# Moving most of the first norm's scale-and-shift from ScalarE and GpSimd to VectorE, with separate ready semaphores and later table stores

A Trainium2 kernel in raw Bass, reviewed for correctness before it was run.

## The reference

~~~python
import math
import jax, jax.numpy as jnp
from jax import lax
import numpy as np
D_MODEL = 1024
BATCH = 1
SEQ = 2048
DEPTH = 1
CHUNK = 64
CONV_CH = 512
CONV_HEADS = 8
CONV_WIDTH = 31
SSM_CH = 512
SSM_GROUP_CH = 16
SSM_GROUPS = SSM_CH // SSM_GROUP_CH
SSM_STATE = 64
D_MIX = CONV_CH + SSM_CH
D_IN = 2 * CONV_CH + SSM_CH
N_EXPERTS = 64
TOP_K = 8
N_ROUTE_GROUPS = 8
TOPK_ROUTE_GROUPS = 4
D_EXPERT = 256
ROUTED_SCALE = 2.5
MOE_BLOCK = 128
NORM_EPS = 1e-6
kernel_name = 'hymba_conformer_s5_moe_block'
def rms_norm(x, g):
    xf = x.astype(jnp.float32)
    y = xf * lax.rsqrt(jnp.mean(xf * xf, axis=-1, keepdims=True) + NORM_EPS)
    return (y * g.astype(jnp.float32)).astype(x.dtype)
def swiglu(x, w_gate, w_up, w_down):
    return (jax.nn.silu(x @ w_gate) * (x @ w_up)) @ w_down
def conv_module(v, conv_w, conv_b, ln_g, ln_b):
    y = lax.conv_general_dilated(v, conv_w, window_strides=(1,), padding=[(CONV_WIDTH - 1, 0)],
                                 dimension_numbers=('NWC', 'WIO', 'NWC'),
                                 feature_group_count=CONV_CH) + conv_b
    yf = y.astype(jnp.float32)
    mu = jnp.mean(yf, axis=-1, keepdims=True)
    var = jnp.mean(jnp.square(yf - mu), axis=-1, keepdims=True)
    yn = (yf - mu) * lax.rsqrt(var + NORM_EPS) * ln_g.astype(jnp.float32) + ln_b.astype(jnp.float32)
    return jax.nn.silu(yn).astype(v.dtype)
def _complex_affine_combine(e1, e2):
    a1r, a1i, b1r, b1i = e1
    a2r, a2i, b2r, b2i = e2
    ar = a2r * a1r - a2i * a1i
    ai = a2r * a1i + a2i * a1r
    br = a2r * b1r - a2i * b1i + b2r
    bi = a2r * b1i + a2i * b1r + b2i
    return (ar, ai, br, bi)
def s5_layer(u, a_re, a_im, log_dt, b_re, b_im, c_re, c_im, d_skip, w_glu, b_glu):
    bsz, seq, _ = u.shape
    f32 = jnp.float32
    uf = u.astype(f32).reshape(bsz, seq, SSM_GROUPS, SSM_GROUP_CH)
    ar = a_re.astype(f32)
    ai = a_im.astype(f32)
    dt = jnp.exp(log_dt.astype(f32))[:, None]
    mag = jnp.exp(ar * dt)
    lr = mag * jnp.cos(ai * dt)
    li = mag * jnp.sin(ai * dt)
    den = ar * ar + ai * ai
    nr = lr - 1.0
    kr = (nr * ar + li * ai) / den
    ki = (li * ar - nr * ai) / den
    br_ = b_re.astype(f32)
    bi_ = b_im.astype(f32)
    bbr = kr[..., None] * br_ - ki[..., None] * bi_
    bbi = kr[..., None] * bi_ + ki[..., None] * br_
    bu_r = jnp.einsum('blgh,gph->blgp', uf, bbr)
    bu_i = jnp.einsum('blgh,gph->blgp', uf, bbi)
    lam_r = jnp.broadcast_to(lr, bu_r.shape)
    lam_i = jnp.broadcast_to(li, bu_i.shape)
    _, _, s_r, s_i = lax.associative_scan(_complex_affine_combine, (lam_r, lam_i, bu_r, bu_i), axis=1)
    y = (jnp.einsum('blgp,ghp->blgh', s_r, c_re.astype(f32))
         - jnp.einsum('blgp,ghp->blgh', s_i, c_im.astype(f32))
         + d_skip.astype(f32).reshape(SSM_GROUPS, SSM_GROUP_CH) * uf)
    g = jax.nn.gelu(y.reshape(bsz, seq, SSM_CH))
    out = g * jax.nn.sigmoid(g @ w_glu.astype(f32) + b_glu.astype(f32))
    return out.astype(u.dtype)
def dropless_experts(hf, gate_w, top_idx, we_gate, we_up, we_down):
    n_tok, d = hf.shape
    n_assign = n_tok * TOP_K
    flat_e = top_idx.reshape(-1).astype(jnp.int32)
    flat_t = jnp.repeat(jnp.arange(n_tok, dtype=jnp.int32), TOP_K)
    flat_w = gate_w.reshape(-1).astype(hf.dtype)
    order = jnp.argsort(flat_e)
    sorted_e = flat_e[order]
    counts = jnp.bincount(flat_e, length=N_EXPERTS).astype(jnp.int32)
    padded = (counts + MOE_BLOCK - 1) // MOE_BLOCK * MOE_BLOCK
    starts = jnp.cumsum(counts) - counts
    pends = jnp.cumsum(padded)
    pstarts = pends - padded
    dest = pstarts[sorted_e] + jnp.arange(n_assign, dtype=jnp.int32) - starts[sorted_e]
    n_blocks = (n_assign + N_EXPERTS * (MOE_BLOCK - 1) + MOE_BLOCK - 1) // MOE_BLOCK
    n_rows = n_blocks * MOE_BLOCK
    row_tok = jnp.full((n_rows,), n_tok, jnp.int32).at[dest].set(flat_t[order])
    row_w = jnp.zeros((n_rows,), hf.dtype).at[dest].set(flat_w[order])
    block_e = jnp.minimum(
        jnp.searchsorted(pends, jnp.arange(n_blocks, dtype=jnp.int32) * MOE_BLOCK, side='right'),
        N_EXPERTS - 1).astype(jnp.int32)
    x_pad = jnp.concatenate([hf, jnp.zeros((1, d), hf.dtype)], axis=0)
    def block_fn(args):
        tok, w, e = args
        return swiglu(x_pad[tok], we_gate[e], we_up[e], we_down[e]) * w[:, None]
    ys = lax.map(block_fn, (row_tok.reshape(n_blocks, MOE_BLOCK), row_w.reshape(n_blocks, MOE_BLOCK), block_e))
    out = jnp.zeros((n_tok + 1, d), hf.dtype).at[row_tok].add(ys.reshape(n_rows, d))
    return out[:n_tok]
def moe_ffn(h, w_router, b_router, we_gate, we_up, we_down, ws_gate, ws_up, ws_down):
    bsz, seq, d = h.shape
    n_tok = bsz * seq
    hf = h.reshape(n_tok, d)
    scores = jax.nn.sigmoid(hf.astype(jnp.float32) @ w_router.astype(jnp.float32))
    biased = scores + b_router.astype(jnp.float32)
    grp = biased.reshape(n_tok, N_ROUTE_GROUPS, N_EXPERTS // N_ROUTE_GROUPS)
    grp_score = lax.top_k(grp, 2)[0].sum(-1)
    _, top_grp = lax.top_k(grp_score, TOPK_ROUTE_GROUPS)
    grp_mask = jax.nn.one_hot(top_grp, N_ROUTE_GROUPS, dtype=jnp.float32).sum(1) > 0
    exp_mask = jnp.repeat(grp_mask, N_EXPERTS // N_ROUTE_GROUPS, axis=1)
    _, top_idx = lax.top_k(jnp.where(exp_mask, biased, -jnp.inf), TOP_K)
    sel = jnp.take_along_axis(scores, top_idx, axis=1)
    gate_w = sel / (sel.sum(-1, keepdims=True) + 1e-20) * ROUTED_SCALE
    routed = dropless_experts(hf, gate_w, top_idx, we_gate, we_up, we_down)
    shared = swiglu(hf, ws_gate, ws_up, ws_down)
    return (routed + shared).reshape(bsz, seq, d)
def setup_inputs(seed: int = 0) -> dict:
    key = jax.random.key(seed)
    ks = iter(jax.random.split(key, 40))
    f32 = jnp.float32
    def nrm(shape, scale):
        return jax.random.normal(next(ks), shape, f32) * scale
    def gain(shape):
        return 1.0 + nrm(shape, 0.05)
    L = DEPTH
    G, P, H = SSM_GROUPS, SSM_STATE, SSM_GROUP_CH
    inp = {}
    inp['x'] = nrm((BATCH, SEQ, D_MODEL), 1.0)
    inp['c'] = nrm((BATCH, D_MODEL), 1.0)
    inp['w_ada'] = nrm((L, D_MODEL, 6 * D_MODEL), D_MODEL ** -0.5)
    inp['b_ada'] = nrm((L, 6 * D_MODEL), 0.02)
    inp['g_pre_mix'] = gain((L, D_MODEL))
    inp['g_post_mix'] = gain((L, D_MODEL))
    inp['w_in'] = nrm((L, D_MODEL, D_IN), D_MODEL ** -0.5)
    inp['conv_w'] = nrm((L, CONV_WIDTH, 1, CONV_CH), CONV_WIDTH ** -0.5)
    inp['conv_b'] = nrm((L, CONV_CH), 0.02)
    inp['conv_ln_g'] = gain((L, CONV_CH))
    inp['conv_ln_b'] = nrm((L, CONV_CH), 0.02)
    inp['ssm_a_re'] = -0.5 + nrm((L, G, P), 0.01)
    inp['ssm_a_im'] = jnp.broadcast_to(jnp.pi * jnp.arange(P, dtype=f32), (L, G, P)) + nrm((L, G, P), 0.01)
    inp['ssm_log_dt'] = jax.random.uniform(next(ks), (L, G), f32, minval=math.log(0.001), maxval=math.log(0.1))
    inp['ssm_b_re'] = nrm((L, G, P, H), (2 * H) ** -0.5)
    inp['ssm_b_im'] = nrm((L, G, P, H), (2 * H) ** -0.5)
    inp['ssm_c_re'] = nrm((L, G, H, P), (2 * P) ** -0.5)
    inp['ssm_c_im'] = nrm((L, G, H, P), (2 * P) ** -0.5)
    inp['ssm_d'] = nrm((L, SSM_CH), 1.0)
    inp['ssm_w_glu'] = nrm((L, SSM_CH, SSM_CH), SSM_CH ** -0.5)
    inp['ssm_b_glu'] = nrm((L, SSM_CH), 0.02)
    inp['g_out_conv'] = gain((L, CONV_CH))
    inp['g_out_ssm'] = gain((L, SSM_CH))
    inp['w_out'] = nrm((L, D_MIX, D_MODEL), D_MIX ** -0.5)
    inp['g_pre_ffn'] = gain((L, D_MODEL))
    inp['g_post_ffn'] = gain((L, D_MODEL))
    inp['w_router'] = nrm((L, D_MODEL, N_EXPERTS), D_MODEL ** -0.5)
    inp['b_router'] = nrm((L, N_EXPERTS), 0.01)
    inp['we_gate'] = nrm((L, N_EXPERTS, D_MODEL, D_EXPERT), D_MODEL ** -0.5)
    inp['we_up'] = nrm((L, N_EXPERTS, D_MODEL, D_EXPERT), D_MODEL ** -0.5)
    inp['we_down'] = nrm((L, N_EXPERTS, D_EXPERT, D_MODEL), D_EXPERT ** -0.5)
    inp['ws_gate'] = nrm((L, D_MODEL, D_EXPERT), D_MODEL ** -0.5)
    inp['ws_up'] = nrm((L, D_MODEL, D_EXPERT), D_MODEL ** -0.5)
    inp['ws_down'] = nrm((L, D_EXPERT, D_MODEL), D_EXPERT ** -0.5)
    return inp
def reference(x, c, w_ada, b_ada, g_pre_mix, g_post_mix, w_in, conv_w, conv_b, conv_ln_g, conv_ln_b,
              ssm_a_re, ssm_a_im, ssm_log_dt, ssm_b_re, ssm_b_im, ssm_c_re, ssm_c_im, ssm_d,
              ssm_w_glu, ssm_b_glu, g_out_conv, g_out_ssm, w_out, g_pre_ffn, g_post_ffn,
              w_router, b_router, we_gate, we_up, we_down, ws_gate, ws_up, ws_down):
    for l in range(DEPTH):
        mod = jax.nn.silu(c) @ w_ada[l] + b_ada[l]
        sh_m, sc_m, gt_m, sh_f, sc_f, gt_f = [m[:, None, :] for m in jnp.split(mod, 6, axis=-1)]
        h = rms_norm(x, g_pre_mix[l]) * (1.0 + sc_m) + sh_m
        z = h @ w_in[l]
        z_val = z[..., :CONV_CH]
        z_gate = z[..., CONV_CH:2 * CONV_CH]
        z_ssm = z[..., 2 * CONV_CH:]
        a_out = conv_module(z_val * jax.nn.sigmoid(z_gate), conv_w[l], conv_b[l], conv_ln_g[l], conv_ln_b[l])
        b_out = s5_layer(z_ssm, ssm_a_re[l], ssm_a_im[l], ssm_log_dt[l], ssm_b_re[l], ssm_b_im[l],
                         ssm_c_re[l], ssm_c_im[l], ssm_d[l], ssm_w_glu[l], ssm_b_glu[l])
        mixed = jnp.concatenate([rms_norm(a_out, g_out_conv[l]), rms_norm(b_out, g_out_ssm[l])], axis=-1)
        o = mixed @ w_out[l]
        x = x + gt_m * rms_norm(o, g_post_mix[l])
        h = rms_norm(x, g_pre_ffn[l]) * (1.0 + sc_f) + sh_f
        y = moe_ffn(h, w_router[l], b_router[l], we_gate[l], we_up[l], we_down[l],
                    ws_gate[l], ws_up[l], ws_down[l])
        x = x + gt_f * rms_norm(y, g_post_ffn[l])
    return x
_drawn_inputs = setup_inputs
def setup_inputs(seed=0):
    import zlib
    import numpy as np
    out = dict(_drawn_inputs(seed))
    spreads = {}
    factors = {'ssm_a_re': 5.791, 'ssm_b_glu': 2.85}
    for name, (base, spread) in spreads.items():
        noise = np.random.default_rng([zlib.crc32(name.encode()), seed]).standard_normal(out[name].shape)
        drawn = base * np.exp(spread * noise) if base else spread * noise
        out[name] = __import__('jax').numpy.asarray(drawn.astype(out[name].dtype))
    for name, factor in factors.items():
        out[name] = (out[name] * factor).astype(out[name].dtype)
    return out
~~~

## The kernel before

This version passed the check below.

Parts that the change does not touch are left out, as marked.

~~~python
from contextlib import ExitStack
import numpy as np
import concourse.bass as bass
from concourse import mybir
ALU = mybir.AluOpType
ACT = mybir.ActivationFunctionType
AX = mybir.AxisListType
F32 = mybir.dt.float32
F32R = mybir.dt.float32r
BF16 = mybir.dt.bfloat16
I32 = mybir.dt.int32
U32 = mybir.dt.uint32
P = 128
T, D = 2048, 1024
KD = D // P
NH = 2
HT = T // NH
TPH = HT // P
NT = T // P
CC = 512
CT = CC // P
TAPS = 31
PAD = TAPS - 1
CH = TPH
NC = HT // CH
G, HG, S = 32, 16, 64
NPR = G // 2
E, TOPK, NG, TOPG = 64, 8, 8, 4
DE = 256
FE = DE // P
BLK = 128
NB = (T * TOPK + E * (BLK - 1)) // BLK + 1
NB += NB % 2
NROW = NB + 2
NCOL = NB + 4
EPS = 1e-6
AREA = 50104
BIG = 1e30
WG = 2 * KD * DE
WSLOT = WG + FE * D
NGC = 4
GC = WG // NGC
WC = WSLOT // 3
class Chain:
    def __init__(self, eng, sem):
        self.eng, self.sem, self.n = eng, sem, 0
    def add(self, ins):
        ins.then_inc(self.sem, 1)
        self.n += 1
        return self.n
    def sync(self):
# ... lines 52 to 58 left out
def build(nc, A, out):
    ctx = ExitStack()
    with ctx:
        def sb(name, shape, dt=F32):
            return ctx.enter_context(nc.sbuf_tensor(name, shape, dt))
        def sem(name):
            return ctx.enter_context(nc.semaphore(name))
        def dram(name, shape, dt=F32):
            return nc.dram_tensor(name, shape, dt).ap()
        mod_d = dram("mod_d", [6, D])
        tab_d = dram("tab_d", [P, 12288])
        et_d = dram("et_d", [P, 4096])
        mix_d = dram("mix_d", [NT, P, KD, P])
# ... lines 72 to 76 left out
        with nc.sbuf_tensor("arena", [P, AREA], F32) as arena:
            pass
        with ExitStack() as low:
            raw = low.enter_context(nc.sbuf_tensor("raw", [P, 2 * WSLOT], F32))
            whi = low.enter_context(nc.sbuf_tensor("whi", [P, 2 * WSLOT], F32R))
            wlo = low.enter_context(nc.sbuf_tensor("wlo", [P, 2 * WSLOT], F32R))
            with nc.sbuf_tensor("ws_raw", [P, WC], F32) as ws_raw:
                pass
            xhi, xlo = (low.enter_context(nc.sbuf_tensor(n, [P, D], F32R)) for n in ("xhi", "xlo"))
            hhi, hlo = (low.enter_context(nc.sbuf_tensor(n, [P, DE], F32R)) for n in ("hhi", "hlo"))
# ... lines 87 to 97 left out
        tabs = cut(8192)
        vacc = cut(4216 + 4096)
        wio = cut(4096)
        xbr = cut(3072)
        work = cut(3904)
        hT = big0.rearrange("p (k t) -> p k t", k=KD)
        U = us.rearrange("p (g j h) -> p g j h", g=G, j=CH)
        SR = us[:, 0:2048].rearrange("p (r c) -> p r c", r=NPR)
        SI = us[:, 2048:4096].rearrange("p (r c) -> p r c", r=NPR)
        UT = ut.rearrange("p (g c) -> p g c", g=G)
        GA = ut.rearrange("p (q i c) -> p q i c", q=CT, i=CH)
        EC = eg[:, 0:2048].rearrange("p (r c) -> p r c", r=NPR)
        ES = eg[:, 2048:4096].rearrange("p (r c) -> p r c", r=NPR)
        gT = eg[:, 0:4096].rearrange("p (q t) -> p q t", q=CT)
        arow, brow = eg[:, 4096:5120], eg[:, 5120:6144]
        RT = tabs[:, 0:4096].rearrange("p (g m) -> p g m", g=G)
        TOE = tabs[:, 0:4096].rearrange("p (g m) -> p g m", g=G)
        COR = tabs[:, 4096:6144].rearrange("p (r m) -> p r m", r=NPR)
        COI = tabs[:, 6144:8192].rearrange("p (r m) -> p r m", r=NPR)
        v = vacc[:, 0:4216].rearrange("p (q t) -> p q t", q=CT)
        cacc = vacc[:, 4216:8312].rearrange("p (q t) -> p q t", q=CT)
        wz = wio.rearrange("p (s n) -> p s n", s=2)
        xb = xbr.rearrange("p (s n) -> p s n", s=3)
        rot = work[:, 0:2048].rearrange("p (s n) -> p s n", s=4)
        sg = [work[:, 2048:2560], work[:, 2560:3072]]
# ... lines 123 to 143 left out
        psm = ctx.enter_context(nc.psum_tensor("psm", [P, 8, 512], F32))
# ... lines 145 to 163 left out
        s_rt_ready = sem("rt_ready")
        s_tab_out = sem("tab_out")
        s_phasor_ready = sem("phasor_ready")
        s_et_out = sem("et_out")
# ... lines 168 to 171 left out
        s_x_in2 = sem("x_in2")
        s_arow_ready = sem("arow_ready")
        s_tp_full = sem("tp_full")
        s_mm_full = sem("mm_full")
# ... lines 176 to 214 left out
        s_cnt_ready = sem("cnt_ready")
        s_be_out = sem("be_out")
        s_be_back = sem("be_back")
        s_xp_in = sem("xp_in")
        s_y_free = sem("y_free")
        s_fo_ready = sem("fo_ready")
        s_fin_out = sem("fin_out")
        s_tp_free = sem("tp_free")
        s_mm_free = sem("mm_free")
        s_dv_free = sem("dv_free")
        s_const_ok = sem("const_ok")
        s_nat_ready = sem("nat_ready")
        s_csig_ok = sem("csig_ok")
        s_c_ready = sem("c_ready")
        s_r_ready = sem("r_ready")
        s_xn_ready = sem("xn_ready")
        s_states_ready = sem("states_ready")
        s_conv_ready = sem("conv_ready")
        s_yn_ready = sem("yn_ready")
        s_wout_ready = sem("wout_ready")
        s_h2t_free = sem("h2t_free")
        s_h2t_full = sem("h2t_full")
        s_sc_ready = sem("sc_ready")
        s_lg_full = sem("lg_full")
        s_ssn_ready = sem("ssn_ready")
        s_ss_full = sem("ss_full")
        s_oa_ready = sem("oa_ready")
        s_oa_full = sem("oa_full")
        s_o_ready = sem("o_ready")
        s_sel_ready = sem("sel_ready")
        s_pos_full = sem("pos_full")
# ... lines 246 to 259 left out
        s_sg_free = sem("sg_free")
        s_stat_ready = sem("stat_ready")
        s_xr_ready = sem("xr_ready")
        s_v_tail = sem("v_tail")
        s_ly_full = sem("ly_full")
# ... lines 265 to 294 left out
        for h in range(NH):
            tpk += [("hT", h, i, b) for i in range(TPH) for b in range(2)]
            if h == 1:
                for i in range(TPH + 1):
                    tpk += [("LF", 0, i)] if i < TPH else []
                    tpk += [("LB", 0, i - 1)] if i >= 1 else []
            tpk += [("UT", h, n) for n in range(8)]
            tpk += [("GT", h, q, b) for q in range(CT) for b in range(2)]
# ... lines 303 to 306 left out
        for i in range(TPH + 1):
            tpk += [("LF", 1, i)] if i < TPH else []
            tpk += [("LB", 1, i - 1)] if i >= 1 else []
        dvk = [("nat", 0)] + [("ada", n) for n in range(12)] + [("C", n) for n in range(3)]
        dvk += [("RT", n) for n in range(8)] + [("TOE", n) for n in range(8)]
        for h in range(NH):
            dvk += [("V", h, n, w) for n in range(4) for w in range(2)]
        TPN, MMN, DVN = numbered(tpk), numbered(mmk), numbered(dvk)
        C1, C2 = 6.28125, float(np.float32(2 * np.pi - 6.28125))
        C3 = float(2 * np.pi - 6.28125 - np.float64(np.float32(2 * np.pi - 6.28125)))
        MAGIC = 1.5 * 2.0 ** 23
# ... lines 318 to 322 left out
        L = work[:, 0:9 * G * 2].rearrange("p (w k g) -> p w k g", w=2, k=9)
        LP = work[:, 576:576 + 9 * NPR * 2].rearrange("p (w k r) -> p w k r", w=2, k=9)
        dup = work[:, 864:864 + 256].rearrange("p (n g) -> p n g", n=8)
        Y1 = work[:, 1120:1632].rearrange("p (g h) -> p g h", g=G)
        CRP = work[:, 1632:1888].rearrange("p (r h) -> p r h", r=NPR)
        CIP = work[:, 1888:2144].rearrange("p (r h) -> p r h", r=NPR)
        CN = work[:, 2144:3680].rearrange("p (w q m) -> p w q m", w=3, q=4)
# ... lines 330 to 333 left out
        PT = [wio[:, 2048 + n * 1024:3072 + n * 1024] for n in range(2)] + [eg[:, 4096:5120], eg[:, 5120:6144]]
        R = big0[:, 0:G * 15 * HG].rearrange("p (g s h) -> p g s h", g=G, s=15)
        ctoe = cacc.rearrange("p q t -> p (q t)").rearrange("p (g m) -> p g m", g=G)
        vflat = vacc[:, 0:4096]
        ccor = vflat[:, 0:2048].rearrange("p (r i h) -> p r i h", r=NPR, i=CH)
        ccoi = vflat[:, 2048:4096].rearrange("p (r i h) -> p r i h", r=NPR, i=CH)
        wada = [us.rearrange("p (k n) -> p k n", k=KD), ut.rearrange("p (k n) -> p k n", k=KD)]
        x_t = A["x"][0].rearrange("(i p) d -> i p d", p=P)
# ... lines 342 to 361 left out
        NSMALL, NFIRST = len(small), len(first)
# ... lines 363 to 365 left out
        V, SC, TE, PO, SY = nc.vector, nc.scalar, nc.tensor, nc.gpsimd, nc.sync
# ... lines 367 to 393 left out
        DD = ut[:, 0:1024].rearrange("p (i e) -> p i e", i=NT)
# ... lines 395 to 407 left out
        W = work
# ... lines 409 to 428 left out
        XH, XL = (a[:, :].rearrange("p (k t) -> p k t", k=KD) for a in (xhi, xlo))
        HH, HL = (a[:, :].rearrange("p (f t) -> p f t", f=FE) for a in (hhi, hlo))
# ... lines 431 to 444 left out
        SGN, BON = numbered(sgk), numbered(bok)
        @blk.sync
        def _(sp):
# ... lines 448 to 463 left out
            sp.wait_ge(s_rt_ready, 8)
            SY.dma_start(tab_d[:, 0:4096], tabs[:, 0:4096]).then_inc(s_tab_out, 16)
            sp.wait_ge(s_phasor_ready, 1)
            SY.dma_start(et_d, eg[:, 0:4096]).then_inc(s_et_out, 16)
            sp.wait_ge(s_mod_out0, 6 * 16)
            sp.wait_ge(s_mod_out1, 6 * 16)
            sp.wait_ge(s_toe_ready, 1)
            SY.dma_start(brow, mod_d[0].partition_broadcast(P)).then_inc(s_rows_in, 16)
            SY.dma_start(arow, mod_d[1].partition_broadcast(P)).then_inc(s_rows_in, 16)
            SY.dma_start(xb[:, 2, :], A["g_pre_mix"][0].partition_broadcast(P)).then_inc(s_rows_in, 16)
            xin = [s_x_in0, s_x_in1, s_x_in2]
            def load_x(n):
                if n == 2:
                    sp.wait_ge(s_arow_ready, 1)
                if n >= 3:
                    h, i = divmod(n - 3, TPH)
                    sp.wait_ge(s_tp_full, TPN["hT", h, i, 1] + 1)
                SY.dma_start(xb[:, n % 3, :], x_t[n]).then_inc(xin[n % 3], 16)
            def load_wz_ssm(h):
                if h:
# ... lines 484 to 487 left out
            def load_wz_conv(h, q):
                sp.wait_ge(s_mm_full, (MMN["zs", h, 7] if q < 2 else MMN["zc", h, q - 2, 1, 1]) + 1)
                for w in range(2):
                    SY.dma_start(wz_conv(q)[:, w], win_d[:, :, w * CC + q * P:w * CC + (q + 1) * P])\
# ... lines 492 to 496 left out
            def load_toe(h):
                sp.wait_ge(s_dv_full, DVN["V", h, 3, 1] + 1)
                if h == 0:
                    sp.wait_ge(s_tab_out, 48)
                SY.dma_start(tabs, tab_d[:, 4096:12288]).then_inc(s_tab_in, 16)
            def store_bo(key):
                n = BON[key]
                sp.wait_ge(s_bo_full, n + 1)
                o = [s_bo_out0, s_bo_out1][n % 2]
                src = bo[:, n % 2, :].rearrange("p (a t) -> p a t", a=4)
                if key[0] == "ln":
                    SY.dma_start(mix_d[key[1] * TPH + key[2], :, 0:CT, :], src).then_inc(o, 16)
                else:
                    _, h, b, q = key
                    i0 = h * TPH + 4 * b
                    SY.dma_start(mix_d[i0:i0 + 4, :, CT + q, :].rearrange("i p t -> p i t"), src).then_inc(o, 16)
            sp.wait_ge(s_toe_ready, 1)
            load_x(0)
            load_x(1)
            load_wz_ssm(0)
            SY.dma_start(tab_d[:, 4096:8192], vacc[:, 4216:8312]).then_inc(s_tab_out, 16)
            SY.dma_start(tab_d[:, 8192:12288], vflat).then_inc(s_tab_out, 16)
            for n in range(2, TPH + 3):
                load_x(n)
            load_wz_conv(0, 0)
            load_wz_conv(0, 1)
            load_toe(0)
            load_wz_conv(0, 2)
            load_wz_conv(0, 3)
            load_wglu(0)
            sp.wait_ge(s_mm_full, MMN["Y", 0, 7] + 1)
            SY.dma_start(tabs[:, 0:4096], tab_d[:, 0:4096]).then_inc(s_tab_in, 16)
            for b in range(2):
                for q in range(CT):
                    store_bo(("glu", 0, b, q))
            load_wz_ssm(1)
            SY.dma_start(eg[:, 0:4096], et_d).then_inc(s_et_in, 16)
            for n in range(TPH + 3, NT):
                load_x(n)
            for i in range(TPH):
# ... lines 537 to 554 left out
            def load_w(base, gate, up, down, number, split=None):
                gu = raw[:, bass.ds(base, WG)].rearrange("p (k w f) -> p k w f", k=KD, w=2)
                if split is not None:
                    sp.wait_ge(s_wlo_ready, split)
                if number is not None:
                    sp.wait_ge(s_wgate_in, number)
                SY.dma_start(gu[:, :, 0, :], gate.rearrange("(k p) f -> p k f", p=P)).then_inc(s_wgate_in, 16)
                if number is not None:
                    sp.wait_ge(s_wup_in, number)
                SY.dma_start(gu[:, :, 1, :], up.rearrange("(k p) f -> p k f", p=P)).then_inc(s_wup_in, 16)
                if split is not None:
                    sp.wait_ge(s_wlow_ready, split)
                if number is not None:
                    sp.wait_ge(s_wdown_in, number)
                SY.dma_start(raw[:, bass.ds(base + WG, FE * D)].rearrange("p (k f) -> p k f", k=FE),
                             down.rearrange("(k p) f -> p k f", p=P)).then_inc(s_wdown_in, 16)
            def load_expert(n, number):
                e = sp.value_load(berow[0:1, bass.ds(n + 2 * P, 1)], min_val=0, max_val=E - 1)
                base, split = (n & 1) * WSLOT, None
                if not isinstance(n, int):
                    split, number, base = (sp.value_load(a[:, bass.ds(n, 1)], min_val=m, max_val=t)
                                           for a, m, t in ((n_split, 1, E), (n_come, 16, 16 * E), (n_base, 0, WSLOT)))
# ... lines 577 to 587 left out
            def load_tile(i):
# ... lines 589 to 594 left out
                SY.dma_start(mixb[:, i % 2], mix_d[i]).then_inc([s_mix_in0, s_mix_in1][i % 2], 16)
                SY.dma_start(xb[:, i % 2, :], x_t[i]).then_inc([s_xs_in0, s_xs_in1][i % 2], 16)
            sp.wait_ge(s_zero_ok, 1)
            SY.dma_start(h2_d[T:T + BLK, :], xb[:, 2, :]).then_inc(s_h2z_out, 16)
            SY.dma_start(acc_d[T:T + BLK, :], xb[:, 2, :]).then_inc(s_h2z_out, 16)
            load_tile(0)
            load_tile(1)
            for i in range(NT):
                sp.wait_ge(s_x1_ready, i + 1)
                SY.dma_start(x1_d[i * P:(i + 1) * P, :], xb[:, i % 2, :]).then_inc([s_x1_out0, s_x1_out1][i % 2], 16)
                sp.wait_ge(s_h2_ready, i + 1)
                SY.dma_start(h2_d[i * P:(i + 1) * P, :], h2b[:, i % 2, :]).then_inc([s_h2_out0, s_h2_out1][i % 2], 16)
# ... lines 607 to 675 left out
        def _(pe):
# ... lines 677 to 712 left out
                    m = TE.transpose(b[:, j * P:(j + 1) * P], R[:, 4 * n + j, 0:CH, :].rearrange("p s h -> p (s h)"), ident[:, :])
                m.then_inc(s_dv_full, 1)
            pe.wait_ge(s_c_ready, 2)
            for n in range(8):
                b = take_dv(("TOE", n))
                for j in range(4):
                    g = 4 * n + j
                    for i in range(CH):
                        m = TE.matmul(b[:, j * P + i * HG:j * P + (i + 1) * HG],
                                      R[:, g, CH - 1 - i:2 * CH - 1 - i, :].rearrange("p s h -> p (s h)"), Y1[:, g, :],
                                      start=True, stop=True)
                m.then_inc(s_dv_full, 1)
            def to_hT(h):
                for i in range(TPH):
                    n = h * TPH + i
                    pe.wait_ge(s_xn_ready, n + 1)
                    for c in range(2):
                        b = take_tp(("hT", h, i, c))
                        for k in range(4):
                            m = TE.transpose(b[:, k * P:(k + 1) * P], xb[:, n % 3, (4 * c + k) * P:(4 * c + k + 1) * P], ident[:, :])
                        m.then_inc(s_tp_full, 1)
            def z_ssm(h, steps=range(CH)):
                for j in steps:
                    if j == 0:
                        pe.wait_ge(s_tp_free, TPN["hT", h, TPH - 1, 1] + 1)
                        pe.wait_ge(s_wz_in0, 96 * h + 16)
                        pe.wait_ge(s_wz_in1, 80 * h + 16)
                    b = take_mm(("zs", h, j))
                    for k in range(KD):
                        m = TE.matmul(b[:, :], hT[:, k, :].rearrange("p (c j) -> p j c", j=CH)[:, j, :],
                                      wio[:, k * CC:(k + 1) * CC], start=(k == 0), stop=(k == KD - 1))
# ... lines 744 to 751 left out
            def inputs_to_state(h):
                pe.wait_ge(s_tp_free, TPN["UT", h, 7] + 1)
                if h == 0:
                    pe.wait_ge(s_rt_ready, 8)
                else:
                    pe.wait_ge(s_tab_in, 32)
                for n in range(4):
# ... lines 759 to 823 left out
            for h in range(NH):
                to_hT(h)
                if h == 0:
                    z_ssm(0)
                else:
                    norm_turns(0)
                u_transposed(h)
# ... lines 831 to 891 left out
            def turn_rows(b, w, routed=False):
                if routed:
                    pe.wait_ge([s_xr_in0, s_xr_in1][w], ((b - NT) >> 1) * 16 + 16)
                else:
                    pe.wait_ge([s_xg_in0, s_xg_in1][w], (b >> 1) * 16 + 16)
                for k in range(KD):
# ... lines 898 to 908 left out
            def down(b, slot, first=False):
                pe.wait_ge(s_ht_ready, b + 1)
                if not first:
                    pe.wait_ge(s_y_act, b)
                for c in range(2):
# ... lines 914 to 965 left out
        def _(act):
# ... lines 967 to 971 left out
            act.wait_ge(s_dt_ready, 1)
            ch.add(SC.activation(nmag, nar, ACT.Exp, scale=ndt[:, 1:2]))
            ch.add(SC.activation(nm8, nar, ACT.Exp, scale=ndt[:, 2:3]))
            act.wait_ge(s_nat_angle, 1)
            ch.add(SC.activation(nsin, nr_, ACT.Sin))
            ch.add(SC.activation(ncos, nr_, ACT.Sin, scale=0.5))
            ch.add(SC.activation(ns8, nn, ACT.Sin))
            ch.add(SC.activation(nc8, nn, ACT.Sin, scale=0.5))
            ch.sync()
            SC.copy(nden, nar).then_inc(s_nat_trig, 1)
            xin = [s_x_in0, s_x_in1, s_x_in2]
            def to_hT(h):
                def square(n):
# ... lines 985 to 987 left out
                    elif h == 0:
                        act.wait_ge(s_toe_ready, 1)
                    SC.activation(work[:, 2048:3072], xb[:, n % 3, :], ACT.Square, accum_out=st[:, n:n + 1]).then_inc(s_sq_ready, 1)
                def evac(i):
                    for c in range(2):
                        n = TPN["hT", h, i, c]
                        act.wait_ge(s_tp_full, n + 1)
                        SC.copy(hT[:, 4 * c:4 * c + 4, i * P:(i + 1) * P], tp[n % 2].rearrange("p (k t) -> p k t", k=4)).then_inc(s_tp_free, 1)
                if h:
                    act.wait_ge(s_sg_free, SGN["glu", 0, 1, CT - 1] + 1)
                square(h * TPH)
                for i in range(TPH):
                    n = h * TPH + i
                    if i + 1 < TPH:
                        square(n + 1)
                    act.wait_ge(s_stat_ready, n + 1)
                    SC.activation(xb[:, n % 3, :], xb[:, n % 3, :], ACT.Copy, scale=st[:, 32 + n:33 + n]).then_inc(s_xr_ready, 1)
                    if i:
                        evac(i - 1)
                evac(TPH - 1)
            def z_ssm(h, steps=range(CH)):
                for j in steps:
                    n = MMN["zs", h, j]
                    act.wait_ge(s_mm_full, n + 1)
                    SC.copy(U[:, :, j, :], mm[n % 2].rearrange("p (g h) -> p g h", g=G)).then_inc(s_mm_free, 1)
            def u_transposed(h):
                for n in range(8):
                    k = TPN["UT", h, n]
                    act.wait_ge(s_tp_full, k + 1)
                    SC.copy(ut[:, n * 512:(n + 1) * 512], tp[k % 2]).then_inc(s_tp_free, 1)
            def z_conv(h):
                for q in range(CT):
                    for b in range(2):
# ... lines 1021 to 1024 left out
                        if h == 0 and q == 0 and b == 0:
                            act.wait_ge(s_tab_out, 48)
                        SC.copy(v[:, q, PAD + b * 512:PAD + (b + 1) * 512], mm[n % 2]).then_inc(s_mm_free, 1)
                        act.wait_ge(s_mm_full, n + 2)
# ... lines 1029 to 1053 left out
            def norm_turns(h):
                for i in range(TPH + 1):
# ... lines 1056 to 1061 left out
                    if i >= 1:
# ... lines 1063 to 1066 left out
                        for q in range(CT):
                            m = SC.activation(ly[:, q * P:(q + 1) * P], tp[n % 2][:, q * P:(q + 1) * P], ACT.Identity,
                                              bias=col[:, 2, q:q + 1], scale=col[:, 1, q:q + 1])
                        m.then_inc(s_tp_free, 1)
                        act.wait_ge(s_tp_free, n + 1)
# ... lines 1072 to 1074 left out
            for h in range(NH):
                to_hT(h)
                if h == 0:
                    z_ssm(0)
                else:
                    norm_turns(0)
                u_transposed(h)
# ... lines 1082 to 1087 left out
            for k in range(KD):
                SC.activation(wout[:, k, :], wout[:, k, :], ACT.Copy, scale=gout[:, k:k + 1]).then_inc(s_wout_ready, 1)
            norm_turns(1)
            def square_mix(i):
# ... lines 1092 to 1096 left out
            for i in range(NT + 2):
                c0 = 16 * (i % 2)
                if i < NT:
                    act.wait_ge(s_oa_full, i + 1)
                    act.wait_ge(s_rr_ready, i + 1)
                    if i:
                        act.wait_ge(s_x1_ready, i)
                    SC.activation(ob, psm[:, 0:2, :].rearrange("p a n -> p (a n)"), ACT.Copy, scale=st[:, c0 + 2:c0 + 3]).then_inc(s_oa_ready, 1)
                if i + 1 < NT:
                    square_mix(i + 1)
# ... lines 1107 to 1125 left out
                if i < NT:
                    act.wait_ge(s_x1_ready, i + 1)
                    act.wait_ge(s_so_ready, i + 1)
                    SC.activation(junk, xb[:, i % 2, :], ACT.Square, accum_out=st[:, c0 + 7:c0 + 8]).then_inc(s_s1_ready, 1)
            def rows_high(b):
                act.wait_ge(s_xt_full, b + 1)
# ... lines 1132 to 1216 left out
        def _(dve):
# ... lines 1218 to 1331 left out
            for n in range(8):
                b = got(("TOE", n))
                for j in range(4):
                    g = 4 * n + j
                    m = stt(ctoe[:, g, :], ident[:, :], DC[:, g:g + 1], b[:, j * P:(j + 1) * P], ALU.mult, ALU.add)
                    if j == 3:
                        m.then_inc(s_dv_free, 1)
                    else:
                        add(m)
                lr, li = (LP[:, w, n + 1].unsqueeze(2).to_broadcast([P, NPR, HG]) for w in range(2))
                t = [PT[j][:, 0:256].rearrange("p (r h) -> p r h", r=NPR) for j in range(4)]
                do(tt(t[0], CRP, lr, ALU.mult), tt(t[1], CIP, li, ALU.mult), tt(t[2], CRP, li, ALU.mult), tt(t[3], CIP, lr, ALU.mult))
                do(tt(ccor[:, :, n, :], t[0], t[1], ALU.subtract), stt(ccoi[:, :, n, :], t[2], -1.0, t[3], ALU.mult, ALU.subtract))
            dve.wait_ge(s_dv_free, DVN["TOE", 7] + 1)
            V.tensor_copy(ndt[:, 3:4], ndt[:, 0:1]).then_inc(s_toe_ready, 1)
            dve.wait_ge(s_rows_in, 48)
            stt(arow, arow, 1.0, xb[:, 2, :], ALU.add, ALU.mult).then_inc(s_arow_ready, 1)
            dve.wait_ge(s_tab_out, 48)
            do(V.memset(v[:, :, 0:PAD], 0.0))
            def states(h):
                if h:
                    dve.wait_ge(s_et_in, 16)
                    c8, s8, l0, l1 = lam8[:, 3], lam8[:, 4], last[:, 0], last[:, 1]
                    t = [rot[:, n, 0:NPR] for n in range(4)]
                    do(tt(t[0], c8, l0, ALU.mult), tt(t[1], s8, l1, ALU.mult), tt(t[2], s8, l0, ALU.mult), tt(t[3], c8, l1, ALU.mult))
                    do(tt(last[:, 2], t[0], t[1], ALU.subtract), tt(last[:, 3], t[2], t[3], ALU.add))
                t = [rot[:, n, :].rearrange("p (r c) -> p r c", r=4) for n in range(4)]
                for n in range(4):
                    r = slice(4 * n, 4 * n + 4)
                    vr = got(("V", h, n, 0)).rearrange("p (r c) -> p r c", r=4)
                    add(tt(t[0], vr, EC[:, r], ALU.mult))
                    tt(t[3], vr, ES[:, r], ALU.mult).then_inc(s_dv_free, 1)
                    vi = got(("V", h, n, 1)).rearrange("p (r c) -> p r c", r=4)
# ... lines 1365 to 1369 left out
                    for q in range(4 * n, 4 * n + 4):
                        for w, a in ((0, SR), (1, SI)):
                            add(V.tensor_tensor_scan(a[:, q, :], lam8[:, 2, q:q + 1].to_broadcast([P, NC]), a[:, q, :],
                                                     last[:, 2 + w, q:q + 1] if h else 0.0, ALU.mult, ALU.add))
                    sync()
                    do(tt(t[0], SR[:, r], EC[:, r], ALU.mult), tt(t[1], SI[:, r], ES[:, r], ALU.mult),
                       tt(t[2], SR[:, r], ES[:, r], ALU.mult), tt(t[3], SI[:, r], EC[:, r], ALU.mult))
                    for w, (a, x0, x1, op) in enumerate(((SR, t[0], t[1], ALU.subtract), (SI, t[2], t[3], ALU.add))):
                        add(tt(a[:, r, 1:NC], x0[:, :, 0:NC - 1], x1[:, :, 0:NC - 1], op))
                        if h == 0:
                            add(tt(last[:, w, r], x0[:, :, NC - 1], x1[:, :, NC - 1], op))
                            add(V.memset(a[:, r, 0:1], 0.0))
                        else:
                            add(V.tensor_copy(a[:, r, 0], last[:, w, r]))
                    sync()
                    V.tensor_copy(ndt[:, 3:4], ndt[:, 0:1]).then_inc(s_states_ready, 1)
            def conv(h):
                if h:
                    dve.wait_ge(s_tp_full, TPN["LF", 0, TPH - 1] + 1)
                for q in range(CT):
# ... lines 1390 to 1392 left out
                    for k in range(1, TAPS):
                        m = stt(o, v[:, q, k:k + HT], cw[:, q, k:k + 1], o, ALU.mult, ALU.add)
                        if k < TAPS - 1:
                            do(m)
                        else:
                            m.then_inc(s_conv_ready, 1)
                    if h == 0:
                        dve.wait_ge(s_conv_ready, q + 1)
                        V.tensor_copy(v[:, q, 0:PAD], v[:, q, HT:HT + PAD]).then_inc(s_v_tail, 1)
            def norm_stats(h):
                for i in range(TPH):
                    k = h * TPH + i
                    dve.wait_ge(s_tp_free, TPN["LF", h, i] + 1)
                    if k:
                        dve.wait_ge(s_yn_ready, k)
                    do(V.bn_stats(bn[:, 0:6], ytok[:, :]))
                    V.bn_aggr(bn[:, 6:8], bn[:, 0:6]).then_inc(s_bn_ready, 1)
                    dve.wait_ge(s_bn_ready, k + 1)
            states(0)
            conv(0)
            norm_stats(0)
            states(1)
            conv(1)
            norm_stats(1)
            dve.wait_ge(s_row_in, 7 * 16)
            do(tt(rows[:, 0], rows[:, 0], rtmp[:, 0], ALU.mult), stt(rows[:, 1], rows[:, 1], 1.0, rtmp[:, 1], ALU.add, ALU.mult),
               tt(rows[:, 3], rows[:, 3], rtmp[:, 2], ALU.mult), V.memset(selcum[:, 0, :], 0.0), V.memset(ones64, 1.0))
            V.tensor_copy(ndt[:, 3:4], ndt[:, 0:1]).then_inc(s_row_ready, 1)
            dve.wait_ge(s_wr_in, 32)
            def choose(i):
                dve.wait_ge(s_sc_ready, i + 1)
                do(tt(biased, scores, rbias, ALU.add))
                for g in range(NG):
                    add(V.max(v8[:, g, :], biased[:, g * 8:(g + 1) * 8]))
                sync()
                do(tt(gs, v8[:, :, 0], v8[:, :, 1], ALU.add))
# ... lines 1429 to 1447 left out
            for i in range(NT + 2):
                c0 = 16 * (i % 2)
                if i < NT:
# ... lines 1451 to 1453 left out
                    dve.wait_ge(s_oa_ready, i + 1)
                    stt(ob, psm[:, 4:6, :].rearrange("p a n -> p (a n)"), st[:, c0 + 3:c0 + 4], ob, ALU.mult, ALU.add).then_inc(s_o_ready, 1)
                    dve.wait_ge(s_ro_ready, i + 1)
                    stt(ob, ob, st[:, c0 + 6:c0 + 7], rows[:, 0], ALU.mult, ALU.mult).then_inc(s_t_ready, 1)
                    dve.wait_ge(s_r1_ready, i + 1)
                    if i >= 2:
                        dve.wait_ge(s_h2t_full, i - 1)
                        dve.wait_ge([s_h2_out0, s_h2_out1][i % 2], 16 * (i // 2))
                    stt(h2b[:, i % 2, :], xb[:, i % 2, :], st[:, c0 + 9:c0 + 10], rows[:, 1], ALU.mult, ALU.mult).then_inc(s_ha_ready, 1)
                if i >= 2:
                    choose(i - 2)
# ... lines 1465 to 1503 left out
            def addresses():
# ... lines 1505 to 1507 left out
                do(V.tensor_copy(bf_, bi), V.tensor_copy(qf, qi))
                do(stt(di, qf, float(NCOL), bf_, ALU.mult, ALU.add))
            def block_rows():
                dve.wait_ge(s_be_back, 16)
# ... lines 1512 to 1525 left out
            def hidden(b, w):
                dve.wait_ge(s_sig_ready, b + 1)
                tt(htmp, psm[:, 0, 0:DE], sigb, ALU.mult).then_inc(s_hm_ready, 1)
                dve.wait_ge(s_hm_ready, b + 1)
                stt(hs, htmp, w, psm[:, 0, DE:2 * DE], ALU.mult, ALU.mult).then_inc(s_h_full, 1)
            def h_low(b):
                dve.wait_ge(s_ht_high, b + 1)
# ... lines 1533 to 1565 left out
            for i in range(NT):
                dve.wait_ge(s_fr_ready, i + 1)
                x = fin[i]
                stt(x, x, st[:, 32 + i:33 + i], rows[:, 3], ALU.mult, ALU.mult).then_inc(s_ft_ready, 1)
                dve.wait_ge(s_ft_ready, i + 1)
                if i == 0:
# ... lines 1572 to 1576 left out
        def _(pool):
            ch = Chain(pool, s_pool_step)
            do, add = ch.do, ch.add
            do(PO.memset(ident[:, :], 0.0), PO.memset(tri[:, :], 1.0), PO.memset(sel8[:, :, :], 1.0),
               PO.memset(oneb[:, :], 1.0), PO.memset(one[:, :], 1.0), PO.memset(mhalf[:, :], -0.5))
            do(PO.affine_select(out=ident[:, :], in_=ident[:, :], compare_op=ALU.not_equal, fill=1.0, base=0, pattern=[[-1, P]], channel_multiplier=1),
               PO.affine_select(out=tri[:, :], in_=tri[:, :], compare_op=ALU.is_gt, fill=0.0, base=0, pattern=[[1, P]], channel_multiplier=-1),
               PO.affine_select(out=sel8[:, :, :], in_=sel8[:, :, :], compare_op=ALU.is_gt, fill=0.0, base=0, pattern=[[1, NG], [-1, NG]], channel_multiplier=0))
            PO.memset(st[:, 63:64], 0.0).then_inc(s_const_ok, 1)
            def rsqrt(out_, tmp, sq, n, done):
                do(PO.tensor_scalar(tmp, sq, 1.0 / n, EPS, ALU.mult, ALU.add))
                PO.tensor_tensor(out_, tmp, mhalf[:, :], ALU.pow).then_inc(done, 1)
            def to_h(h):
                for i in range(TPH):
                    n = h * TPH + i
                    pool.wait_ge(s_sq_ready, n + 1)
                    rsqrt(st[:, 32 + n:33 + n], st[:, 16 + n:17 + n], st[:, n:n + 1], D, s_stat_ready)
                    if n == 0:
                        pool.wait_ge(s_arow_ready, 1)
                    pool.wait_ge(s_xr_ready, n + 1)
                    x = xb[:, n % 3, :]
                    do(PO.tensor_tensor(x, x, arow, ALU.mult))
                    PO.tensor_tensor(x, x, brow, ALU.add).then_inc(s_xn_ready, 1)
            def gate(h):
                for q in range(CT):
                    for b in range(2):
                        pool.wait_ge(s_mm_free, MMN["zc", h, q, b, 1] + 1)
                        k = SGN["zc", h, q, b]
                        o = v[:, q, PAD + b * 512:PAD + (b + 1) * 512]
                        do(PO.tensor_tensor(o, o, sg[k % 2], ALU.mult))
                        PO.memset(st[:, 62:63], 0.0).then_inc(s_sg_free, 1)
                        PO.memset(st[:, 61:62], 0.0).then_inc(s_v_ready, 1)
            def out_slot(key):
                n = BON[key]
                if n >= 2:
                    pool.wait_ge([s_bo_out0, s_bo_out1][n % 2], 16 * (n // 2))
                return bo[:, n % 2, :]
            def glu(h):
# ... lines 1615 to 1622 left out
            def norm(h):
# ... lines 1624 to 1630 left out
                for i in range(TPH):
# ... lines 1632 to 1635 left out
                    if k:
                        pool.wait_ge(s_tp_full, (TPN["LB", h, i - 1] if i else TPN["LB", 0, TPH - 1]) + 1)
                    PO.tensor_scalar(yn, ytok[:, :], bn[:, 6:7], st[:, 49:50], ALU.subtract, ALU.mult).then_inc(s_yn_ready, 1)
                    if i:
                        finish(i - 1)
                finish(TPH - 1)
            for h in range(NH):
# ... lines 1643 to 1646 left out
                glu(h)
            do(PO.memset(xb[:, 2, :], 0.0))
            PO.memset(st[:, 61:62], 0.0).then_inc(s_zero_ok, 1)
            norm(1)
# ... lines 1651 to 1661 left out
            for i in range(NT):
                c0 = 16 * (i % 2)
                pool.wait_ge(s_ssn_ready, i + 1)
                for f in range(2):
                    m = PO.tensor_tensor(st[:, c0 + 2 + f:c0 + 3 + f], st[:, c0 + f:c0 + f + 1], mhalf[:, :], ALU.pow)
                    if f == 0:
                        do(m)
                    else:
                        m.then_inc(s_rr_ready, 1)
                pool.wait_ge(s_so_ready, i + 1)
                rsqrt(st[:, c0 + 6:c0 + 7], st[:, c0 + 5:c0 + 6], st[:, c0 + 4:c0 + 5], D, s_ro_ready)
                pool.wait_ge(s_t_ready, i + 1)
                pool.wait_ge([s_xs_in0, s_xs_in1][i % 2], 16 * (i // 2 + 1))
                x = xb[:, i % 2, :]
                PO.tensor_tensor(x, x, ob, ALU.add).then_inc(s_x1_ready, 1)
                pool.wait_ge(s_s1_ready, i + 1)
# ... lines 1678 to 1747 left out
_INS = ["x", "c", "w_ada", "b_ada", "g_pre_mix", "g_post_mix", "w_in", "conv_w", "conv_b", "conv_ln_g", "conv_ln_b",
# ... lines 1749 to 1751 left out
def kernel(**inputs):
# ... lines 1753 to 1758 left out
    for name in _INS:
        a = _np.ascontiguousarray(inputs[name])
        arrays[f"in_{name}_dram"] = a
        args[name] = nc.dram_tensor(f"in_{name}_dram", a.shape, _mybir.dt.from_np(a.dtype), kind="ExternalInput").ap()
    out = nc.dram_tensor("out_0_dram", (1, T, D), _mybir.dt.float32, kind="ExternalOutput").ap()
# ... lines 1764 to 1767 left out
~~~

## The change

The pre-mix RMS norm used a ScalarE scaling pass and two GpSimd passes per token tile. The change does the same arithmetic in two VectorE instructions for 13 of the 16 tiles. Tiles 8, 9 and 10 stay on ScalarE and GpSimd, because VectorE is then busy with the first half's scan and convolution. Each producer gets its own ready semaphore, and the two large table stores move behind the first loads of `x` so that they do not delay the norm.

~~~diff
--- before.py
+++ after.py
@@ -32,8 +32,10 @@
 NB = (T * TOPK + E * (BLK - 1)) // BLK + 1
 NB += NB % 2
 NROW = NB + 2
 NCOL = NB + 4
+XPOOL = (TPH, TPH + 1, TPH + 2)
+XDVE = tuple(n for n in range(NT) if n not in XPOOL)
 EPS = 1e-6
 AREA = 50104
 BIG = 1e30
 WG = 2 * KD * DE
@@ -226,8 +228,9 @@
         s_nat_ready = sem("nat_ready")
         s_csig_ok = sem("csig_ok")
         s_c_ready = sem("c_ready")
         s_r_ready = sem("r_ready")
+        s_xnp_ready = sem("xnp_ready")
         s_xn_ready = sem("xn_ready")
         s_states_ready = sem("states_ready")
         s_conv_ready = sem("conv_ready")
         s_yn_ready = sem("yn_ready")
@@ -513,12 +516,13 @@
             sp.wait_ge(s_toe_ready, 1)
             load_x(0)
             load_x(1)
             load_wz_ssm(0)
-            SY.dma_start(tab_d[:, 4096:8192], vacc[:, 4216:8312]).then_inc(s_tab_out, 16)
-            SY.dma_start(tab_d[:, 8192:12288], vflat).then_inc(s_tab_out, 16)
             for n in range(2, TPH + 3):
                 load_x(n)
+                if n == TPH - 1:
+                    SY.dma_start(tab_d[:, 4096:8192], vacc[:, 4216:8312]).then_inc(s_tab_out, 16)
+                    SY.dma_start(tab_d[:, 8192:12288], vflat).then_inc(s_tab_out, 16)
             load_wz_conv(0, 0)
             load_wz_conv(0, 1)
             load_toe(0)
             load_wz_conv(0, 2)
@@ -724,9 +728,12 @@
                 m.then_inc(s_dv_full, 1)
             def to_hT(h):
                 for i in range(TPH):
                     n = h * TPH + i
-                    pe.wait_ge(s_xn_ready, n + 1)
+                    if n in XPOOL:
+                        pe.wait_ge(s_xnp_ready, XPOOL.index(n) + 1)
+                    else:
+                        pe.wait_ge(s_xn_ready, XDVE.index(n) + 1)
                     for c in range(2):
                         b = take_tp(("hT", h, i, c))
                         for k in range(4):
                             m = TE.transpose(b[:, k * P:(k + 1) * P], xb[:, n % 3, (4 * c + k) * P:(4 * c + k + 1) * P], ident[:, :])
@@ -999,10 +1006,11 @@
                 for i in range(TPH):
                     n = h * TPH + i
                     if i + 1 < TPH:
                         square(n + 1)
-                    act.wait_ge(s_stat_ready, n + 1)
-                    SC.activation(xb[:, n % 3, :], xb[:, n % 3, :], ACT.Copy, scale=st[:, 32 + n:33 + n]).then_inc(s_xr_ready, 1)
+                    if n in XPOOL:
+                        act.wait_ge(s_stat_ready, n + 1)
+                        SC.activation(xb[:, n % 3, :], xb[:, n % 3, :], ACT.Copy, scale=st[:, 32 + n:33 + n]).then_inc(s_xr_ready, 1)
                     if i:
                         evac(i - 1)
                 evac(TPH - 1)
             def z_ssm(h, steps=range(CH)):
@@ -1345,8 +1353,18 @@
             dve.wait_ge(s_dv_free, DVN["TOE", 7] + 1)
             V.tensor_copy(ndt[:, 3:4], ndt[:, 0:1]).then_inc(s_toe_ready, 1)
             dve.wait_ge(s_rows_in, 48)
             stt(arow, arow, 1.0, xb[:, 2, :], ALU.add, ALU.mult).then_inc(s_arow_ready, 1)
+            def modulate(h):
+                for n in range(h * TPH, (h + 1) * TPH):
+                    if n in XDVE:
+                        dve.wait_ge(s_stat_ready, n + 1)
+                        if n == 0:
+                            dve.wait_ge(s_arow_ready, 1)
+                        x = xb[:, n % 3, :]
+                        do(stt(x, x, st[:, 32 + n:33 + n], arow, ALU.mult, ALU.mult))
+                        tt(x, x, brow, ALU.add).then_inc(s_xn_ready, 1)
+            modulate(0)
             dve.wait_ge(s_tab_out, 48)
             do(V.memset(v[:, :, 0:PAD], 0.0))
             def states(h):
                 if h:
@@ -1409,8 +1427,9 @@
                     V.bn_aggr(bn[:, 6:8], bn[:, 0:6]).then_inc(s_bn_ready, 1)
                     dve.wait_ge(s_bn_ready, k + 1)
             states(0)
             conv(0)
+            modulate(1)
             norm_stats(0)
             states(1)
             conv(1)
             norm_stats(1)
@@ -1590,14 +1609,14 @@
                 for i in range(TPH):
                     n = h * TPH + i
                     pool.wait_ge(s_sq_ready, n + 1)
                     rsqrt(st[:, 32 + n:33 + n], st[:, 16 + n:17 + n], st[:, n:n + 1], D, s_stat_ready)
-                    if n == 0:
+                    if n in XPOOL:
                         pool.wait_ge(s_arow_ready, 1)
-                    pool.wait_ge(s_xr_ready, n + 1)
-                    x = xb[:, n % 3, :]
-                    do(PO.tensor_tensor(x, x, arow, ALU.mult))
-                    PO.tensor_tensor(x, x, brow, ALU.add).then_inc(s_xn_ready, 1)
+                        pool.wait_ge(s_xr_ready, XPOOL.index(n) + 1)
+                        x = xb[:, n % 3, :]
+                        do(PO.tensor_tensor(x, x, arow, ALU.mult))
+                        PO.tensor_tensor(x, x, brow, ALU.add).then_inc(s_xnp_ready, 1)
             def gate(h):
                 for q in range(CT):
                     for b in range(2):
                         pool.wait_ge(s_mm_free, MMN["zc", h, q, b, 1] + 1)
~~~

## The check

The check is the build for the chip, then a run in the instruction-level simulator with its race detector on. The run must end, and the outputs must be finite and agree with the reference within bounds. The ways it can end:

A. it passes
B. a data race: two accesses to the same memory (SBUF, PSUM or DRAM) that nothing orders, a PSUM bank conflict among them
C. a semaphore race: a wait that different increments can meet, or an increment or clear that is not ordered with a wait and can change what the wait sees
D. deadlock or hang: instructions wait on each other for ever, whether the build finds the cycle, the simulator stops, or the run times out
E. NaN or inf turns up in an output or on the way
F. wrong values: finite, but they differ from the reference by more than the check allows
G. a read of memory that was never written or still holds another tile's data, or an access out of bounds
H. the build refuses the kernel: no space, an operand or instruction that the hardware rules do not allow, or a check of the builder such as low-precision accumulation
I. the chip stops the program with an error

## The review, before the run

`TPH` is 8, so `XPOOL` is (8, 9, 10) and `XDVE` is 0..7 and 11..15.

**Counts.**
- `s_xn_ready` is now raised only by VectorE, 8 times in `modulate(0)` and 5 times in `modulate(1)`. The PE waits `XDVE.index(n) + 1`, which is 1..8 for the first half and 9..13 for tiles 11..15.
- `s_xnp_ready` is raised only by GpSimd, three times, against waits of 1, 2 and 3.
- `s_xr_ready` is raised three times by ScalarE and waited as `XPOOL.index(n) + 1`.
- `s_stat_ready` is still raised once per tile by GpSimd, 16 in all. Every semaphore here keeps a single incrementing engine.

**Buffer `xb`, slot `n % 3`.** VectorE does not wait on the load's semaphore itself. It waits `s_stat_ready >= n + 1`, which follows `s_sq_ready`, and ScalarE's Square read the loaded tile. That orders both the DMA write and ScalarE's read before the in-place `stt`. The `do(...)` completes the `stt` before `tt(x, x, brow, ALU.add)`. The PE waits on the add, and `load_x(n + 3)` waits for the transposes through `s_tp_full`.

**`arow`, `brow`.** VectorE waits `s_rows_in` 48 before making `arow`, which covers `brow` too, and waits `s_arow_ready` before tile 0. GpSimd waits `s_arow_ready` for its three tiles. `load_x(2)` still waits for the read of `xb[:, 2, :]`.

**ScalarE's lost wait.** ScalarE no longer waits `s_stat_ready` for most tiles, and that wait also proved that Square had finished with `work[:, 2048:3072]`, which `sg` reuses. The last `evac` waits for the tile-7 or tile-15 transposes. Those follow VectorE's add, the statistic and that Square, so the order survives.

**Table stores.** They now follow `load_x(7)`, which needs tile 4's transposes and so only VectorE's earlier tiles. VectorE waits `s_tab_out` 48 after `modulate(0)`, which needs no load beyond tile 7. ScalarE's first write to `v` and `load_toe(0)` also wait 48. Nothing in `modulate(0)` touches `vacc`, so the stores read intact tables.

**Deadlock in the second half: the least trusted place.** VectorE reaches tile 11 only after `conv(0)`.
- GpSimd's statistic for tile 11 needs Square(11). That needs `load_x(11)`, which needs tile 8's transposes, which need `s_xnp_ready` 1. None of this needs VectorE.
- ScalarE issues Square(11) before scaling tile 10. Tile 11 takes tile 8's slot, already released, so this closes.
- Squares 12 and 13 need tiles 9 and 10, both on GpSimd. Square(14) needs tile 11's transposes, and ScalarE first drains tile 11 in `evac(3)`. Both wait for VectorE to finish `conv(0)`.
- `states(0)` and `conv(0)` use first-half products and a gate that comes before the second half on the PE, ScalarE and GpSimd.
- `norm_stats(0)` follows `modulate(1)`, matching the PE order of `to_hT(1)` before `norm_turns(0)`.

**Later reuse.** GpSimd's memset of `xb[:, 2, :]` now follows a VectorE write for tile 14. The chain is VectorE, the PE transposes, ScalarE's drain, then the second half's gate and GLU. Those precede the memset.

**Numerics and rules.** `(x * st) * arow + brow` keeps the old multiply order in fp32. All VectorE operands are SBUF at partition 0 with matching 1024-element shapes. The scalar is a [P, 1] fp32 column, a form used elsewhere in the kernel. No PSUM access is added, and one more semaphore should fit.

**Remaining doubt.** A left-out line could still wait on the old count of 16 for `s_xn_ready` or `s_xr_ready`, and would then hang. The three hidden lines in `square` most naturally wait on the load and the previous Square. The visible users have all been renumbered.

Chances: A 88%, B 4%, C 1%, D 4%, E 0.5%, F 1%, G 0.5%, H 0.5%, I 0.5%.

Forecast: A.

## The result

The version passed the check.

## Which parts matter

Each of these was run through the same check:

- the change without its part at lines 517 to 728 (from `SY.dma_start(tab_d[:, 4096:8192], vacc[:, 4216:8312]).then_inc(s_tab_o`) of the kernel before: deadlocked ("DeadlockException: Deadlock detected! / simulate(): machine quiescent with 31 timeline(s) still parked — deadlock: /   core 0 I-1933: parked on SemWait { wait: SyncWait { sync_type: semaphore, id: 183, ant_name: Some("xn_ready"), wait_mode: sem_ge_imm, wait_value: Some(9), wait_reg: None }, receive_overhead_ns: 12 }")
- the change without its part at lines 1003 to 1004 (from `act.wait_ge(s_stat_ready, n + 1)`) of the kernel before: failed with a data race ("RaceCondition: Single-core race (core 0) / READ(arena) without proper synchronization with prior op WRITE(arena) which is Activation instruction #13, but this READ is only synchronized with Activation instructions through #11. / Prior Instruction I-4625 : ACT Activation wait:S[stat_ready]>=1 out=[dt.float32@arena_set+43128:[[50104, 128], [1, 1024]]] in=[dt.float32@arena_set+43128:[[50104, 128], [1, 1024]], 0, dt.float32@st_set+32:[[64, 128], [1, 1]], 0] func=ActivationFunctionType.Copy  update:S[xr_ready]++1")
- the change without its part at lines 1413 to 1599 (from `norm_stats(0)`) of the kernel before: deadlocked ("DeadlockException: Deadlock detected! / simulate(): machine quiescent with 31 timeline(s) still parked — deadlock: /   core 0 I-1321: parked on SemWait { wait: SyncWait { sync_type: semaphore, id: 183, ant_name: Some("xn_ready"), wait_mode: sem_ge_imm, wait_value: Some(2), wait_reg: None }, receive_overhead_ns: 12 }")

## Why

**Two producers, two counters.** `s_xn_ready` is now raised only by VectorE: tiles 0..7 in `modulate(0)`, tiles 11..15 in `modulate(1)`. `s_xnp_ready` is raised only by GpSimd, for tiles 8, 9 and 10. The PE must follow with `pe.wait_ge(s_xnp_ready, XPOOL.index(n) + 1)` and `XDVE.index(n) + 1`.

The run that kept the old PE wait decides this. That wait is `n + 1`, so tile 8 asks for 9, the printed `wait_value: Some(9)`. VectorE gives 8 in the first half. Its ninth increment is tile 11 in `modulate(1)`, after `states(0)` and `conv(0)`. Tile 11's statistic needs `load_x(11)`, and that waits for tile 8's transposes, which the PE has not started. The run also put the table stores back in their old place, so it does not test that move by itself.

**One scaler per tile.** ScalarE must not scale a tile that VectorE owns, because VectorE starts from `s_stat_ready`, the same signal that releases ScalarE's `ACT.Copy`. With the `if n in XPOOL:` guard left out, the race detector stopped the run. The prior write waits on `S[stat_ready]>=1` and reads `st` at column 32, and in `st[:, 32 + n:33 + n]` that is tile 0. The message does not name the reader. By the code it is VectorE's `stt(x, x, ...)`, which waits for nothing from ScalarE later than the Square.

**GpSimd must not wait for a scale that never comes.** The third run left out the new GpSimd body together with the `modulate(1)` call.
- GpSimd raises the statistic for tile 0, then waits for `s_xr_ready` to reach 1.
- ScalarE first raises that for tile 8, in `to_hT(1)`. It is in `evac(1)`, waiting for tile 1's transposes.
- The PE waits for `xn_ready` 2, as printed. VectorE needs the statistic of tile 1, which GpSimd issues after its blocked wait.

The run stops in the first half, so it says nothing about `modulate(1)` itself.

**Placement on VectorE.** `modulate(0)` stands before `dve.wait_ge(s_tab_out, 48)`. The two table stores now follow `load_x(7)`, which waits for tile 4's transposes and so for VectorE's first five tiles. With the wait first, VectorE would hold back the tiles that the stores need: a deadlock (not run).

`modulate(1)` stands before `norm_stats(0)`. The PE runs `to_hT(1)` before `norm_turns(0)`, and `norm_stats(0)` waits for the evacuation of the `LF` transposes. In the other order the PE would wait for tile 11 while VectorE waited for those transposes (not run).

**The slots of `xb`.** The chain for a VectorE tile is load, Square, statistic, `stt`, add, transposes. `do(...)` wraps the `stt` ahead of the add, and `load_x(n + 3)` waits for `s_tp_full`. The full version passed with the race detector on.

**Numerics.** Both paths scale by the statistic, multiply by `arow` and add `brow`. The outputs agreed within bounds.

**Not settled.** No run separates the store move, the call of `modulate(1)` or the choice of exactly three GpSimd tiles. Nothing shown gives a time.

## On a chip

The pass does not show the speed gain. By the Trainium skill's SBUF page, a VectorE instruction with two SBUF inputs and a GpSimd instruction that reads SBUF exclude each other on a shared port for a whole instruction, so the new `stt` and `tt` can hold up GpSimd's work or be held up by it. No chip run is shown.

## The review in hindsight

The forecast was right. The deciding step was the renumbering of each semaphore against its single producer, together with the trace of tile 11 behind tile 8. The runs with parts left out broke at the PE's count, ScalarE's guard and GpSimd's wait.

One step was too broad. On the chain to tile 11's statistic the review wrote "None of this needs VectorE." In the sync queue, `load_x(11)` stands in the loop `for n in range(TPH + 3, NT)`. Before that loop come `load_toe(0)`, which waits for the first half's last `V` fill of `dv`, whose slots VectorE releases, the wait `MMN["Y", 0, 7] + 1`, and the `glu` stores of the first half. The `Y` products appear to use the scan's states, which VectorE signals with `s_states_ready`; the PE's wait for them is in lines left out.

The conclusion stands because `states(0)` comes before `modulate(1)` in VectorE's code. The review came near this in its line that `states(0)` and `conv(0)` use first-half products. The 4% left on deadlock was reasonable, given lines that are left out.

## What to carry to other kernels

When the tiles of one step are shared out between engines, give each producer its own semaphore and renumber every wait by the tile's place in that producer's list; one PE wait left at the old count deadlocked here. When an in-place step moves to another engine, take it off the old engine, and remove or replace the waits on the old engine's signal after checking what else each of them ordered: here a step left on the old engine raced, and a wait left on its signal deadlocked. Then place each moved block in its new engine's code order and follow the buffer slots back through the loads.
